# A change to a kernel

A Trainium2 kernel in raw Bass. Each change is traced through the code before it is run; then its result is given, and at the end why.

## The inputs

From the reference program:

~~~python
D_MODEL = 1024
BATCH = 1
SEQ = 512
DEPTH = 2
N_MEM = 256
D_MIX = D_MODEL
D_RWKV = D_MIX // 2
RW_HEAD = 64
RW_HEADS = D_RWKV // RW_HEAD
RW_W_RANK = 64
RW_A_RANK = 64
RW_G_RANK = 128
RW_V_RANK = 32
RW_SPLITS = [D_RWKV, 2 * D_RWKV, 3 * D_RWKV, 3 * D_RWKV + RW_W_RANK, 3 * D_RWKV + RW_W_RANK + RW_A_RANK]
RW_COLS = 3 * D_RWKV + RW_W_RANK + RW_A_RANK + RW_G_RANK
D_S5 = D_MIX - D_RWKV
S5_CH = 16
S5_GROUPS = D_S5 // S5_CH
S5_STATE = 64
D_IN = RW_COLS + D_S5
XA_HEADS = 4
XA_HEAD = D_MODEL // XA_HEADS
PEER_HEADS = 8
PEER_NKEYS = 128
PEER_N = PEER_NKEYS * PEER_NKEYS
PEER_DQ = 256
PEER_DHALF = PEER_DQ // 2
PEER_TOPK = 16
PEER_BLOCK = 128
RMS_EPS = 1e-6
GN_EPS = 64e-5
kernel_name = 'hybrid_rwkv7_s5_peer_memxattn'
~~~

The reference program's inputs, by name, type and shape:

~~~text
x: float32 [1, 512, 1024]
mem: float32 [1, 256, 1024]
norm_mix: float32 [2, 1024]
w_in: float32 [2, 1024, 2304]
rw_mu: float32 [2, 1792]
rw_w0: float32 [2, 512]
rw_w2: float32 [2, 64, 512]
rw_a0: float32 [2, 512]
rw_a2: float32 [2, 64, 512]
rw_g2: float32 [2, 128, 512]
rw_kk: float32 [2, 512]
rw_ka: float32 [2, 512]
rw_rk: float32 [2, 8, 64]
rw_v0: float32 [1, 512]
rw_v1: float32 [1, 1024, 32]
rw_v2: float32 [1, 32, 512]
rw_lnx_g: float32 [2, 512]
rw_lnx_b: float32 [2, 512]
s5_a_re: float32 [2, 32, 64]
s5_a_im: float32 [2, 32, 64]
s5_log_dt: float32 [2, 32]
s5_b_re: float32 [2, 32, 64, 16]
s5_b_im: float32 [2, 32, 64, 16]
s5_c_re: float32 [2, 32, 16, 64]
s5_c_im: float32 [2, 32, 16, 64]
s5_d: float32 [2, 512]
s5_glu_w: float32 [2, 512, 512]
s5_glu_b: float32 [2, 512]
s5_out_g: float32 [2, 512]
w_out: float32 [2, 1024, 1024]
norm_xa: float32 [2, 1024]
norm_mem: float32 [2, 1024]
xa_wq: float32 [2, 1024, 1024]
xa_wk: float32 [2, 1024, 1024]
xa_wv: float32 [2, 1024, 1024]
xa_wo: float32 [2, 1024, 1024]
norm_ffn: float32 [2, 1024]
peer_wq: float32 [2, 1024, 2048]
peer_keys: float32 [2, 8, 2, 128, 128]
peer_u: float32 [2, 16384, 1024]
peer_v: float32 [2, 16384, 1024]
norm_final: float32 [1024]
~~~

## The kernel

This version passes the check below. Parts that the changes do not touch are left out, as marked.

~~~python
import math
from contextlib import ExitStack
import concourse.bass as bass
from concourse import mybir
F32 = mybir.dt.float32
BF16 = mybir.dt.bfloat16
F32R = mybir.dt.float32r
ALU = mybir.AluOpType
ACT = mybir.ActivationFunctionType
AX = mybir.AxisListType
P = 128
D = 1024
KD = D // P
T = 512
# ... lines 15 to 29 left out
PH, NKEY, TOPK = 8, 128, 16
HALF_KEYS = NKEY // 2
RMS_EPS, GN_EPS = 1e-6, 64e-5
# ... lines 33 to 49 left out
        self.sem, self.base, self.n = sem, 0, 0
    def at(self, n):
        return self.base + n
    def passed(self, n):
        self.base += n
class Program:
    def __init__(self, nc, ctx, dram):
        self.nc, self.ctx, self.dram, self.known = nc, ctx, dram, {}
        self.c, self.made = {}, 0
        self.xT = self.vec = None
    def counts(self, name):
        if name not in self.known:
            self.known[name] = Signal(self.ctx.enter_context(self.nc.semaphore(name)))
            self.known[name].base = int(name in FREEING)
        return self.known[name]
    def sbuf(self, name, shape, dt):
        self.made += 1
        return self.nc.sbuf_tensor(f"{name}_{self.made}", shape, dt)
# ... lines 68 to 71 left out
    def link(ins):
        s.n += 1
        ins.then_inc(s.sem, 1)
        engine.wait_ge(s.sem, s.n)
    return link
def constants(pg):
    nc, c = pg.nc, pg.c
    made = pg.counts("constants_made")
    pool_step = pg.counts("pool_step")
    with nc.Block() as block:
        @block.gpsimd
        def _(pool):
# ... lines 84 to 116 left out
            pool.iota(c["ramp"][:, :], pattern=[[1, NKEY]], base=0, channel_multiplier=0,
                      allow_small_or_imprecise_dtypes=True).then_inc(made.sem, 1)
            pool.wait_ge(made.sem, made.at(1))
        @block.sync
        def _(sp):
            sp.dma_start(pg.xT[:, :, :], pg.dram["xT"]).then_inc(pg.counts("x_loaded").sem, 16)
            sp.wait_ge(pg.counts("x_loaded").sem, 16)
    made.passed(1)
def norm(pg, src, gain, dst, n):
    nc = pg.nc
    squared, summed, meaned, rooted = (pg.counts(s) for s in ("norm_squared", "norm_summed", "norm_meaned", "norm_rooted"))
    vec_step = pg.counts("vec_step")
    with ExitStack() as ctx:
        sq = ctx.enter_context(pg.sbuf("norm_sq", [P, KD, n], F32))
        root = ctx.enter_context(pg.sbuf("norm_root", [P, n], F32))
        rstd = ctx.enter_context(pg.sbuf("norm_rstd", [P, n], F32))
        ps = ctx.enter_context(pg.psum("norm_ps", [P, n], F32))
        block = ctx.enter_context(nc.Block())
        @block.scalar
        def _(act):
            for k in range(KD):
                act.activation(sq[:, k, :], src[:, k, :], ACT.Square).then_inc(squared.sem, 1)
            act.wait_ge(meaned.sem, meaned.at(1))
            act.activation(root[:, :], rstd[:, :], ACT.Sqrt).then_inc(rooted.sem, 1)
        @block.tensor
        def _(pe):
            for k in range(KD):
                pe.wait_ge(squared.sem, squared.at(k + 1))
                last = pe.matmul(ps[:, :], pg.c["ones"][:, :], sq[:, k, :], start=(k == 0), stop=(k == KD - 1))
            last.then_inc(summed.sem, 1)
        @block.vector
        def _(dve):
            link = linker(dve, vec_step)
            dve.wait_ge(summed.sem, summed.at(1))
            dve.tensor_scalar(rstd[:, :], ps[:, :], 1.0 / D, RMS_EPS, ALU.mult, ALU.add).then_inc(meaned.sem, 1)
            dve.wait_ge(rooted.sem, rooted.at(1))
            link(dve.reciprocal(rstd[:, :], root[:, :]))
            for k in range(KD):
                last = dve.scalar_tensor_tensor(out=dst[:, k, :], in0=src[:, k, :], scalar=gain[:, k:k + 1],
                                                in1=rstd[:, :], op0=ALU.mult, op1=ALU.mult)
            link(last)
# ... lines 158 to 160 left out
def split_high(act, out, value):
    return act.activation(out, value, ACT.Copy)
def split_low(dve, out, value, high):
    return dve.tensor_tensor(out, value, high.bitcast(F32), ALU.subtract)
# ... lines 165 to 169 left out
def project(pg, weights, tiles, kt, rhs, n, dest, add=False, parts=None):
# ... lines 171 to 174 left out
    summed = [pg.counts(f"proj_summed{b}") for b in range(2)]
    taken = [pg.counts(f"proj_taken{b}") for b in range(2)]
    rhs_high, rhs_low = pg.counts("rhs_high_made"), pg.counts("rhs_low_made")
    turns = tiles // 2
    with ExitStack() as ctx:
        def buf(name, shape, dt=F32R):
            return ctx.enter_context(pg.sbuf(name, shape, dt))
# ... lines 182 to 184 left out
        ps = [ctx.enter_context(pg.psum(f"proj_ps{b}", [P, n], F32)) for b in range(2)]
        block = ctx.enter_context(nc.Block())
        tile = lambda i, b: dest[:, bass.ds(i * 2 + b, 1), :].rearrange("p a n -> p (a n)")
        @block.sync
        def _(sp):
            with sp.Fori(0, turns) as i:
                for b in range(2):
                    sp.wait_ge(low_made[b].sem, low_made[b].at(0) + i)
                    sp.dma_start(w[b][:, :, :], weights[bass.ds(i * 2 + b, 1), :, :].rearrange("a p (k n) -> p (a k) n", n=P)) \
                        .then_inc(loaded[b].sem, 16)
        @block.tensor
        def _(pe):
            with pe.Fori(0, turns) as i:
                for b in range(2):
                    pe.wait_ge(low_made[b].sem, low_made[b].at(1) + i)
                    pe.wait_ge(taken[b].sem, taken[b].at(0) + i)
                    for k in range(kt):
                        if not parts:
                            pe.wait_ge(rhs_low.sem, rhs_low.at(k + 1))
                        last = product(pe, ps[b][:, :], (wh[b][:, k, :], wl[b][:, k, :]), (rh[:, k, :], rl[:, k, :]),
                                       k == 0, k == kt - 1)
                    last.then_inc(summed[b].sem, 1)
        @block.vector
        def _(dve):
            def rhs_lows(some):
                for k in some:
                    dve.wait_ge(rhs_high.sem, rhs_high.at(k + 1))
                    split_low(dve, rl[:, k, :], rhs[:, k, :], rh[:, k, :]).then_inc(rhs_low.sem, 1)
            def weights_low(b, i):
                dve.wait_ge(high_made[b].sem, high_made[b].at(1) + i)
                split_low(dve, wl[b][:, :, :], w[b][:, :, :], wh[b][:, :, :]).then_inc(low_made[b].sem, 1)
            def take(b, i):
                dve.wait_ge(summed[b].sem, summed[b].at(1) + i)
                dve.tensor_tensor(tile(i, b), tile(i, b), ps[b][:, :], ALU.add).then_inc(taken[b].sem, 1)
# ... lines 219 to 233 left out
        def _(act):
            for b in range(2):
                for k in range(b * kt // 2, 0 if parts else (b + 1) * kt // 2):
                    split_high(act, rh[:, k, :], rhs[:, k, :]).then_inc(rhs_high.sem, 1)
                act.wait_ge(loaded[b].sem, loaded[b].at(16))
                split_high(act, wh[b][:, :, :], w[b][:, :, :]).then_inc(high_made[b].sem, 1)
            def weights_high(b, i):
                act.wait_ge(loaded[b].sem, loaded[b].at(16) + i * 16)
                act.wait_ge(summed[b].sem, summed[b].at(0) + i)
                split_high(act, wh[b][:, :, :], w[b][:, :, :]).then_inc(high_made[b].sem, 1)
            def take(b, i):
                act.wait_ge(summed[b].sem, summed[b].at(1) + i)
                act.activation(tile(i, b), ps[b][:, :], ACT.Copy).then_inc(taken[b].sem, 1)
# ... lines 247 to 260 left out
def vec(pg, name):
    n = {"mu": RW_TILES}.get(name, KD if name.startswith("norm") else KH)
    return pg.vec[:, VEC[name]:VEC[name] + n]
def load_vectors(pg, layer):
    loaded = pg.counts("vectors_loaded")
    with pg.nc.Block() as block:
        @block.sync
        def _(sp):
            sp.dma_start(pg.vec[:, :], pg.dram["vec"][layer]).then_inc(loaded.sem, 16)
            sp.wait_ge(loaded.sem, loaded.at(16))
# ... lines 271 to 273 left out
    def buf(own, name, shape):
        return own.enter_context(pg.sbuf(name, shape, F32))
# ... lines 276 to 302 left out
    vec_step = pg.counts("vec_step")
# ... lines 304 to 306 left out
        block = ctx.enter_context(nc.Block())
# ... lines 308 to 310 left out
        def _(pool):
            pool.memset(zb[:, :, 0:1], 0.0).then_inc(cleared.sem, 1)
        @block.scalar
        def _(act):
            act.activation(mixT[:, KH:KD, :], zb[:, RW_TILES:IN_TILES, 1:T + 1], ACT.Copy).then_inc(moved.sem, 1)
        @block.vector
        def _(dve):
            link = linker(dve, vec_step)
            dve.wait_ge(cleared.sem, cleared.at(1))
            for i in range(RW_TILES):
                link(dve.tensor_tensor(diff[i % 2][:, :], zb[:, i, 0:T], zb[:, i, 1:T + 1], ALU.subtract))
                link(dve.scalar_tensor_tensor(out=places[i], in0=diff[i % 2][:, :], scalar=mu[:, i:i + 1],
                                              in1=zb[:, i, 1:T + 1], op0=ALU.mult, op1=ALU.add))
            if layer == 0:
                link(dve.tensor_copy(pg.v_first[:, :, :], v[:, :, :]))
    cleared.passed(1)
    moved.passed(1)
def rwkv_prepare(pg, layer, rk, wag, h, r, mixT):
# ... lines 329 to 333 left out
    low, low_taken = pg.counts("lora_summed"), pg.counts("lora_taken")
# ... lines 335 to 337 left out
    vec_step, act_step = pg.counts("vec_step"), pg.counts("act_step")
    kinds = (["v"] if layer else []) + ["w", "a", "g"]
    with ExitStack() as ctx:
        def buf(name, shape):
            return ctx.enter_context(pg.sbuf(name, shape, F32))
# ... lines 343 to 346 left out
        ps = [ctx.enter_context(pg.psum(f"prep_ps{b}", [P, T], F32)) for b in range(8)]
        block = ctx.enter_context(nc.Block())
        loads = 5 if layer else 3
        @block.sync
        def _(sp):
            sp.dma_start(wa[0:64], dram["w2"][layer]).then_inc(small_loaded.sem, 16)
            sp.dma_start(wa[64:128], dram["a2"][layer]).then_inc(small_loaded.sem, 16)
            sp.dma_start(g2, dram["g2"][layer]).then_inc(small_loaded.sem, 16)
            if layer:
                sp.dma_start(v1, dram["v1"][layer - 1]).then_inc(small_loaded.sem, 16)
                sp.dma_start(v2, dram["v2"][layer - 1]).then_inc(small_loaded.sem, 16)
        @block.tensor
        def _(pe):
# ... lines 360 to 366 left out
            for m in range(4 * len(kinds)):
# ... lines 368 to 373 left out
                pe.matmul(ps[m % 4][:, :], lhs, rhs, start=True, stop=True).then_inc(low.sem, 1)
# ... lines 375 to 383 left out
        def _(act):
# ... lines 385 to 390 left out
            for m in range(4 * len(kinds)):
                kind, t = kinds[m // 4], m % 4
                act.wait_ge(low.sem, low.at(m + 1))
                if kind == "g":
                    act.activation(gate[:, t, :], ps[m % 4][:, :], ACT.Copy).then_inc(low_taken.sem, 1)
                else:
                    out, bias = {"v": (e, "v0"), "w": (lw, "w0"), "a": (av, "a0")}[kind]
                    act.activation(out[:, t, :], ps[m % 4][:, :], ACT.Sigmoid,
                                   bias=vec(pg, bias)[:, t:t + 1]).then_inc(low_taken.sem, 1)
            act.wait_ge(kk_made.sem, kk_made.at(1))
            for t in range(KH):
                act.activation(e[:, t, :], kk[:, t, :], ACT.Square).then_inc(kk_squared.sem, 1)
# ... lines 403 to 465 left out
    for s in (low, low_taken):
# ... lines 467 to 484 left out
def rwkv_chunks(pg, r, st):
# ... lines 486 to 488 left out
    cleared, vec_step = pg.counts("chunk_cleared"), pg.counts("vec_step")
    with ExitStack() as ctx:
        def buf(name, shape):
            return [ctx.enter_context(pg.sbuf(f"{name}{g}", shape, F32)) for g in range(2)]
        tok = buf("tok", [P, 2, 4, P])
        gram = buf("gram", [P, 4, 3, P])
        low = buf("low", [P, 4, P])
# ... lines 496 to 498 left out
        ps = [ctx.enter_context(pg.psum(f"chunk_ps{b}", [P, 4, P], F32)) for b in range(8)]
        own = [[ps[b] for b in (0, 1, 2, 6)], [ps[b] for b in (3, 4, 5, 7)]]
        block = ctx.enter_context(nc.Block())
# ... lines 502 to 504 left out
        def _(pool):
            pool.memset(st["f"][:, :, :, :], 0.0).then_inc(cleared.sem, 1)
            pool.memset(st["hh"][:, :, :, :], 0.0).then_inc(cleared.sem, 1)
        @block.tensor
        def _(pe):
            for tb in range(TB):
# ... lines 511 to 540 left out
                for lv in range(1, LEVELS + 1):
                    for g in range(2):
                        vector(g, V_OUTER(lv - 1) if lv > 1 else V_LOW)
                        for u in range(4):
                            last = pe.matmul(own[g][0][:, u, :], low[g][:, u, :], invT[g][:, u, :], start=True, stop=True)
# ... lines 546 to 591 left out
        def _(dve):
            link = linker(dve, vec_step)
            four = lambda x: x.rearrange("p (a n) -> p a n", a=1).to_broadcast([P, 4, P])
            for tb in range(TB):
                def await_sum(g, n):
                    dve.wait_ge(done[g].sem, done[g].at(tb * BATCHES + n))
                for g in range(2):
# ... lines 599 to 606 left out
                    for u in range(4):
                        last = dve.tensor_tensor(low[g][:, u, :], ps[6 + u % 2][:, u // 2, :], c["lower_mask"][:, :], ALU.mult)
                    link(last)
                    link(dve.tensor_tensor(inv[g][:, :, :], low[g][:, :, :], four(c["level0_lower"][:, :]), ALU.mult))
# ... lines 611 to 675 left out
def rwkv_states(pg, st):
# ... lines 677 to 679 left out
    with ExitStack() as ctx:
        ps = [ctx.enter_context(pg.psum(f"state_ps{b}", [P, KH, P], F32)) for b in range(2)]
        yps = [ctx.enter_context(pg.psum(f"state_yps{t}", [P, T], F32)) for t in range(KH)]
        block = ctx.enter_context(nc.Block())
# ... lines 684 to 698 left out
        def _(dve):
            for n in range(1, NCH):
                dve.wait_ge(moved.sem, moved.at(n))
                dve.tensor_tensor(st["hh"][:, n, :, :], st["hh"][:, n, :, :], ps[n % 2][:, :, :], ALU.add) \
                    .then_inc(stepped.sem, 1)
            dve.wait_ge(y_summed.sem, y_summed.at(1))
            for t in range(KH):
                last = dve.tensor_tensor(st["y"][:, t, CH:T], st["y"][:, t, CH:T], yps[t][:, CH:T], ALU.add)
            last.then_inc(y_taken.sem, 1)
# ... lines 708 to 711 left out
def rwkv_finish(pg, r, st, mixT):
    nc, y, v = pg.nc, st["y"], st["rq"]
    summed, squared, rooted = pg.counts("gn_summed"), pg.counts("gn_squared"), pg.counts("gn_rooted")
    centred, varied = pg.counts("gn_centred"), pg.counts("gn_varied")
    vec_step = pg.counts("vec_step")
    with ExitStack() as ctx:
        ps = [ctx.enter_context(pg.psum(f"gn_ps{b}", [P, T], F32)) for b in range(8)]
        block = ctx.enter_context(nc.Block())
        @block.tensor
        def _(pe):
            for t in range(KH):
                last = pe.matmul(ps[t][:, :], pg.c["head_ones"][:, :], y[:, t, :], start=True, stop=True)
            last.then_inc(summed.sem, 1)
            pe.wait_ge(squared.sem, squared.at(1))
            for t in range(KH):
                last = pe.matmul(ps[4 + t][:, :], pg.c["head_ones"][:, :], v[:, t, :], start=True, stop=True)
            last.then_inc(summed.sem, 1)
        @block.scalar
        def _(act):
            act.wait_ge(centred.sem, centred.at(1))
            act.activation(v[:, :, :], y[:, :, :], ACT.Square).then_inc(squared.sem, 1)
            act.wait_ge(varied.sem, varied.at(1))
            act.activation(v[:, :, :], v[:, :, :], ACT.Sqrt).then_inc(rooted.sem, 1)
        @block.vector
        def _(dve):
            link = linker(dve, vec_step)
            dve.wait_ge(summed.sem, summed.at(1))
# ... lines 739 to 743 left out
            dve.wait_ge(summed.sem, summed.at(2))
# ... lines 745 to 748 left out
            dve.wait_ge(rooted.sem, rooted.at(1))
            link(dve.reciprocal(v[:, :, :], v[:, :, :]))
            link(dve.tensor_tensor(y[:, :, :], y[:, :, :], v[:, :, :], ALU.mult))
            for t in range(KH):
                last = dve.tensor_scalar(y[:, t, :], y[:, t, :], vec(pg, "lnx_g")[:, t:t + 1],
                                         vec(pg, "lnx_b")[:, t:t + 1], ALU.mult, ALU.add)
# ... lines 755 to 757 left out
    summed.passed(2)
    for s in (squared, rooted, centred, varied):
        s.passed(1)
def s5(pg, layer, mixT):
    nc = pg.nc
    with ExitStack() as whole:
        def buf(own, name, shape):
            return own.enter_context(pg.sbuf(name, shape, F32))
        yT = mixT[:, KH:KD, :]
        own = whole.enter_context(ExitStack())
# ... lines 768 to 774 left out
        glu = buf(whole, "s5_glu", [P, KH, T])
        project(pg, pg.dram["glu_w"][layer], KH, KH, yT, T, glu)
        s5_gate(pg, yT, glu, mixT)
def s5_tables(pg, layer, s):
# ... lines 779 to 783 left out
    tapped, vec_step, pool_step = pg.counts("s5_tapped"), pg.counts("vec_step"), pg.counts("pool_step")
    taps_cleared = pg.counts("s5_taps_cleared")
    with ExitStack() as ctx:
        def buf(name, shape):
            return ctx.enter_context(pg.sbuf(name, shape, F32))
# ... lines 789 to 797 left out
        ps = [ctx.enter_context(pg.psum(f"s5t_ps{b}", [P, 4, P], F32)) for b in range(8)]
        block = ctx.enter_context(nc.Block())
        @block.sync
        def _(sp):
            for x, n in ((are, "s5_are"), (aim, "s5_aim"), (dt, "s5_dt")):
                sp.dma_start(x, dram[n][layer]).then_inc(loaded.sem, 16)
            sp.wait_ge(cleared.sem, cleared.at(2))
            for raw, names in ((b_raw, ("s5_bre", "s5_bim")), (c_raw, ("s5_cre", "s5_cim"))):
                for part, n in enumerate(names):
                    view = dram[n][layer].rearrange("(q g) p c -> g p q c", g=2)
                    for g in range(2):
                        sp.dma_start(raw[64 * g:64 * g + 64, part, :, 16 * g:16 * g + 16], view[g]).then_inc(loaded.sem, 16)
# ... lines 810 to 863 left out
        def _(dve):
# ... lines 865 to 897 left out
            link(dve.reciprocal(den, den))
# ... lines 899 to 970 left out
def s5_run(pg, layer, s, mixT, yT):
# ... lines 972 to 976 left out
    cleared, vec_step = pg.counts("s5_state_cleared"), pg.counts("vec_step")
    with ExitStack() as ctx:
        def buf(name, shape):
            return ctx.enter_context(pg.sbuf(name, shape, F32))
        rot, sc, x = buf("s5_rot_in", [P, 2, S5_PAIRS, SN]), buf("s5_scan", [P, 2, S5_PAIRS, SN]), buf("s5_x", [P, 2, S5_PAIRS, SN + 1])
        tmp = buf("s5_tmp", [P, 2, S5_PAIRS, SN])
        with ExitStack() as one:
            sps = [one.enter_context(pg.psum(f"s5s_ps{b}", [P, 4, 2, SN], F32)) for b in range(4)]
            yps = [one.enter_context(pg.psum(f"s5y_ps{b}", [P, SN, SC], F32)) for b in range(4)]
            block = one.enter_context(nc.Block())
            @block.gpsimd
            def _(pool):
                pool.memset(x[:, :, :, 0:1], 0.0).then_inc(cleared.sem, 1)
# ... lines 990 to 1014 left out
            def _(dve):
# ... lines 1016 to 1041 left out
                for t in range(4):
                    dve.wait_ge(y_in.sem, y_in.at(t + 1))
                    dve.scalar_tensor_tensor(out=yT[:, t, :], in0=uT[:, t, :], scalar=vec(pg, "s5_d")[:, t:t + 1],
# ... lines 1045 to 1047 left out
            def _(act):
                for t in range(4):
                    act.wait_ge(skipped.sem, skipped.at(t + 1))
                    act.activation(yT[:, t, :], yT[:, t, :], ACT.Gelu_apprx_tanh).then_inc(gelued.sem, 1)
    for a, k in ((s_in, 1), (x_made, 1), (y_in, 4), (skipped, 4), (gelued, 4), (cleared, 1)):
        a.passed(k)
def s5_gate(pg, yT, glu, mixT):
    nc = pg.nc
    gated, multiplied, squared, summed = (pg.counts(n) for n in ("glu_gated", "glu_multiplied", "glu_squared", "glu_summed"))
    meaned, rooted, vec_step = pg.counts("glu_meaned"), pg.counts("glu_rooted"), pg.counts("vec_step")
    with ExitStack() as ctx:
        rstd = ctx.enter_context(pg.sbuf("glu_rstd", [P, T], F32))
        ps = ctx.enter_context(pg.psum("glu_ps", [P, T], F32))
        block = ctx.enter_context(nc.Block())
        @block.scalar
        def _(act):
            for t in range(KH):
                act.activation(glu[:, t, :], glu[:, t, :], ACT.Sigmoid, bias=vec(pg, "glu_b")[:, t:t + 1]) \
                    .then_inc(gated.sem, 1)
            for t in range(KH):
                act.wait_ge(multiplied.sem, multiplied.at(t + 1))
                act.activation(glu[:, t, :], yT[:, t, :], ACT.Square).then_inc(squared.sem, 1)
            act.wait_ge(meaned.sem, meaned.at(1))
            act.activation(rstd[:, :], rstd[:, :], ACT.Sqrt).then_inc(rooted.sem, 1)
        @block.tensor
        def _(pe):
            for t in range(KH):
                pe.wait_ge(squared.sem, squared.at(t + 1))
                last = pe.matmul(ps[:, :], pg.c["ones"][:, :], glu[:, t, :], start=(t == 0), stop=(t == KH - 1))
            last.then_inc(summed.sem, 1)
        @block.vector
        def _(dve):
# ... lines 1080 to 1083 left out
            dve.wait_ge(summed.sem, summed.at(1))
            dve.tensor_scalar(rstd[:, :], ps[:, :], 1.0 / D_HALF, RMS_EPS, ALU.mult, ALU.add).then_inc(meaned.sem, 1)
            dve.wait_ge(rooted.sem, rooted.at(1))
            link(dve.reciprocal(rstd[:, :], rstd[:, :]))
            for t in range(KH):
                last = dve.scalar_tensor_tensor(out=mixT[:, KH + t, :], in0=yT[:, t, :],
                                                scalar=vec(pg, "out_g")[:, t:t + 1], in1=rstd[:, :],
                                                op0=ALU.mult, op1=ALU.mult)
            link(last)
    for a, k in ((gated, KH), (multiplied, KH), (squared, KH), (summed, 1), (meaned, 1), (rooted, 1)):
        a.passed(k)
def cross_attention(pg, layer):
    nc, dram = pg.nc, pg.dram
    loaded = pg.counts("mem_loaded")
    def buf(own, name, shape):
        return own.enter_context(pg.sbuf(name, shape, F32))
    with ExitStack() as whole:
        v = buf(whole, "xa_v", [P, 2, D])
        kT, qT, h = buf(whole, "xa_k", [P, KD, N_MEM]), buf(whole, "xa_q", [P, KD, T]), buf(whole, "xa_h", [P, KD, T])
        with ExitStack() as own:
            mem, mh = buf(own, "mem", [P, KD, N_MEM]), buf(own, "mem_h", [P, KD, N_MEM])
            with nc.Block() as block:
                @block.sync
                def _(sp):
                    sp.dma_start(mem[:, :, :], dram["memT"]).then_inc(loaded.sem, 16)
                    sp.wait_ge(loaded.sem, loaded.at(16))
            loaded.passed(16)
            norm(pg, mem, vec(pg, "norm_mem"), mh, N_MEM)
            project(pg, dram["xa_wk"][layer], KD, KD, mh, N_MEM, kT)
            memory_values(pg, layer, mh, v)
        norm(pg, pg.xT, vec(pg, "norm_xa"), h, T)
        project(pg, dram["xa_wq"][layer], KD, KD, h, T, qT)
        attend(pg, qT, kT, v, h)
        project(pg, dram["xa_wo"][layer], KD, KD, h, T, pg.xT, add=True)
def memory_values(pg, layer, mh, v):
    nc = pg.nc
    loaded, summed, taken = pg.counts("wv_loaded"), pg.counts("v_summed"), pg.counts("v_taken")
    with ExitStack() as ctx:
        w = ctx.enter_context(pg.sbuf("xa_wv", [P, KD, D], F32))
        ps = [ctx.enter_context(pg.psum(f"v_ps{b}", [P, T], F32)) for b in range(4)]
        block = ctx.enter_context(nc.Block())
        @block.sync
        def _(sp):
            sp.dma_start(w[:, :, :], pg.dram["xa_wv"][layer]).then_inc(loaded.sem, 16)
        @block.tensor
        def _(pe):
            pe.wait_ge(loaded.sem, loaded.at(16))
            for m in range(2):
                for half in range(2):
                    for k in range(KD):
                        last = pe.matmul(ps[2 * m + half][:, :], mh[:, k, m * P:(m + 1) * P],
                                         w[:, k, half * T:(half + 1) * T], start=(k == 0), stop=(k == KD - 1))
                    last.then_inc(summed.sem, 1)
        @block.scalar
        def _(act):
            for m in range(2):
                for half in range(2):
                    act.wait_ge(summed.sem, summed.at(2 * m + half + 1))
                    act.activation(v[:, m, half * T:(half + 1) * T], ps[2 * m + half][:, :], ACT.Copy) \
                        .then_inc(taken.sem, 1)
    loaded.passed(16)
    summed.passed(4)
    taken.passed(4)
def attend(pg, qT, kT, v, oT):
# ... lines 1148 to 1151 left out
    mixed, mix_taken, vec_step = pg.counts("xa_mixed"), pg.counts("xa_mix_taken"), pg.counts("vec_step")
    units = [(hd, tb) for hd in range(XA_HEADS) for tb in range(TB)]
    n = len(units)
    with ExitStack() as ctx:
        def buf(name, shape):
            return ctx.enter_context(pg.sbuf(name, shape, F32))
# ... lines 1158 to 1162 left out
        block = ctx.enter_context(nc.Block())
# ... lines 1164 to 1194 left out
        def _(dve):
# ... lines 1196 to 1201 left out
            for i, (hd, tb) in enumerate(units):
# ... lines 1203 to 1205 left out
                link(dve.reciprocal(stats[:, 2, i:i + 1], stats[:, 1, i:i + 1]))
# ... lines 1207 to 1234 left out
NRAW, NSPLIT, NPS = 3, 3, 2
UPS_HEAD, UPS_BRIDGE = 8, 6
GROUP = 16
GROUPS = T // GROUP
SPILL = 32
SLAB = 16
SLABS = NKEY // SLAB
# ... lines 1242 to 1244 left out
def stream_order():
    order = [("q", 0), ("q", 1)]
    up = 0
    for hd in range(PH):
# ... lines 1249 to 1252 left out
    order += [("u", e) for e in range(up, NKEY)]
    return order
STREAM = stream_order()
UPS = len(STREAM)
BRIDGE = 2 + (PH - 1) * (UPS_HEAD + 2) + UPS_HEAD
# ... lines 1258 to 1288 stand in the diff
    summed, taken = pg.counts("tile_summed"), pg.counts("tile_taken")
    act_stored, act_loaded = ([pg.counts(f"act_{n}{b}") for b in range(2)] for n in ("stored", "loaded"))
    gates_stored, slab_loaded = ([pg.counts(f"gates_{n}{b}") for b in range(2)] for n in ("stored", "loaded"))
    keys_loaded = pg.counts("keys_loaded")
    scored, score_taken, searched = pg.counts("key_scored"), pg.counts("key_score_taken"), pg.counts("key_searched")
    shifted, exped, found = pg.counts("top_shifted"), pg.counts("top_exped"), pg.counts("route_found")
    flipped, flip_taken = pg.counts("route_flipped"), pg.counts("route_flip_taken")
# ... lines 1296 to 1306 stand in the diff
        route = buf("route", [P, 3, T])
        acts_in, mixed = ([buf(f"{n}{b}", [P, T]) for b in range(2)] for n in ("act_in", "weighed"))
        gh, gl = ([buf(f"gate_{n}{b}", [P, T], F32R) for b in range(NSPLIT)] for n in ("high", "low"))
        with ExitStack() as own:
            keys = buf("keys", [P, 2 * PH, NKEY], own=own)
            q = buf("queries", [P, 2, 2, T], own=own)
            sc = buf("key_scores", [P, 2, TB, 2, NKEY], own=own)
            rest = buf("key_rest", [P, 4, 2 * NKEY], own=own)
            top, at = buf("key_top", [P, TB, 2, TOPK], own=own), buf("key_at", [P, TB, 2, TOPK], U32, own=own)
            atf, cand = buf("key_atf", [P, TB, 2, TOPK], own=own), buf("cand", [P, TB, TOPK, TOPK], own=own)
            best, pos = buf("best", [P, TB, PH * TOPK], own=own), buf("pos", [P, TB, TOPK], U32, own=own)
# ... lines 1318 to 1320 left out
            chosen, total = buf("chosen", [P, TB, 3, PH * TOPK], own=own), buf("total", [P, TB * PH, 1], own=own)
        with ExitStack() as own:
            one = [buf(f"onehot{b}", [P, GROUP, NKEY], own=own) for b in range(2)]
# ... lines 1324 to 1329 stand in the diff
        block = ctx.enter_context(nc.Block())
        @block.sync
        def _(sp):
            def load(m):
                if m >= NRAW:
                    sp.wait_ge(low_made.sem, low_made.at(m - NRAW + 1))
                kind, i = STREAM[m] if m < UPS else ("v", m - UPS)
                source = queries[i] if kind == "q" else tables[int(kind == "v")][i]
                sp.dma_start(raw[m % NRAW][:, :], source).then_inc(loaded[m % NRAW].sem, 16)
            def store(m):
                kind, e = STREAM[m]
                if kind == "u":
                    sp.wait_ge(taken.sem, taken.at(m + 1))
                    sp.dma_start(acts[e], up[e % 2][:, :]).then_inc(act_stored[e % 2].sem, 16)
            def store_gates(n):
                sp.wait_ge(gates_taken.sem, gates_taken.at(8 * (n + 1)))
                sp.dma_start(gates[n], spill[n % 2][:, :, :]).then_inc(gates_stored[n % 2].sem, 16)
            def load_slab(s):
                if s >= 2:
                    sp.wait_ge(weighed.sem, weighed.at(SLAB * (s - 1)))
                else:
                    for b in range(2):
                        sp.wait_ge(gates_stored[b].sem, gates_stored[b].at(16 * (T // SPILL // 2)))
                sp.dma_start(slabs[s % 2][:, :, :], gates[:, :, s * SLAB:(s + 1) * SLAB, :].rearrange("g p k t -> p g (k t)")) \
                    .then_inc(slab_loaded[s % 2].sem, 16)
# ... lines 1355 to 1384 stand in the diff
            def tile(m):
                pe.wait_ge(low_made.sem, low_made.at(m + 1))
# ... lines 1387 to 1397 stand in the diff
                for tb in range(TB):
                    for x in range(2):
                        last = pe.matmul(sps[hd % 2][tb // 2][:, tb % 2, x, :], q[:, hd % 2, x, tb * P:(tb + 1) * P],
                                         keys[:, 2 * hd + x, :], start=True, stop=True)
                last.then_inc(scored.sem, 1)
            def spread_gates(g):
                pe.wait_ge(onehots_made.sem, onehots_made.at(g + 1))
                for c in range(GROUP // 4):
                    n = g * (GROUP // 4) + c
                    if n >= GBANKS:
                        pe.wait_ge(gates_taken.sem, gates_taken.at(n - GBANKS + 1))
                    for t in range(4):
# ... lines 1410 to 1416 stand in the diff
            for hd in range(PH):
                if hd == 0:
# ... lines 1419 to 1434 left out
            for g in range(GROUPS):
                for m in range(GROUP_AT[g], GROUP_AT[g + 1]):
                    tile(m)
                spread_gates(g)
            for m in range(GROUP_AT[GROUPS], UPS):
                tile(m)
            for e in range(NKEY):
                m = UPS + e
# ... lines 1443 to 1450 stand in the diff
                last.then_inc(summed.sem, 1)
        @block.scalar
        def _(act):
            def high(m):
                act.wait_ge(loaded[m % NRAW].sem, loaded[m % NRAW].at(16 * (m // NRAW + 1)))
                if m >= NSPLIT:
                    act.wait_ge(summed.sem, summed.at(m - NSPLIT + 1))
                if m >= UPS:
                    act.wait_ge(weighed.sem, weighed.at(m - UPS + 1))
                    split_high(act, gh[m % NSPLIT][:, :], mixed[m % 2][:, :])
                split_high(act, wh[m % NSPLIT][:, :], raw[m % NRAW][:, :]).then_inc(high_made.sem, 1)
            def take(m):
                kind, i = STREAM[m]
                act.wait_ge(summed.sem, summed.at(m + 1))
                if kind == "q":
# ... lines 1466 to 1468 left out
                    act.activation(q[:, hd % 2, x, :], ps[m % NPS][:, :], ACT.Copy).then_inc(taken.sem, 1)
                else:
                    if i >= 2:
                        act.wait_ge(act_stored[i % 2].sem, act_stored[i % 2].at(16 * (i // 2)))
                    act.activation(up[i % 2][:, :], ps[m % NPS][:, :], ACT.Gelu_apprx_tanh).then_inc(taken.sem, 1)
            def step(m):
                take(m)
                if m + NSPLIT < UPS:
                    high(m + NSPLIT)
# ... lines 1478 to 1483 left out
            def take_gates(g):
                for c in range(GROUP // 4):
# ... lines 1486 to 1488 left out
                    if n % 8 == 0 and tg >= 2:
                        act.wait_ge(gates_stored[tg % 2].sem, gates_stored[tg % 2].at(16 * (tg // 2)))
# ... lines 1491 to 1498 stand in the diff
            for hd in range(PH):
                if hd == 0:
# ... lines 1501 to 1517 left out
            for g in range(GROUPS):
                for m in range(GROUP_AT[g], GROUP_AT[g + 1]):
                    step(m)
                take_gates(g)
            for m in range(GROUP_AT[GROUPS], UPS):
                step(m)
            for m in range(UPS, UPS + NKEY):
                high(m)
        @block.vector
        def _(dve):
            link = linker(dve, vec_step)
            done = [0]
            def lows(n):
                for m in range(done[0], min(done[0] + n, UPS)):
                    dve.wait_ge(high_made.sem, high_made.at(m + 1))
                    split_low(dve, wl[m % NSPLIT][:, :], raw[m % NRAW][:, :], wh[m % NSPLIT][:, :]).then_inc(low_made.sem, 1)
                    done[0] = m + 1
            def top16(some):
# ... lines 1536 to 1542 left out
                lows(1)
# ... lines 1544 to 1552 left out
            def search(hd):
                own = slice(hd * TOPK, (hd + 1) * TOPK)
                dve.wait_ge(score_taken.sem, score_taken.at(2 * hd + 2))
                for two_tb in range(2):
                    top16([(sc[:, hd % 2, tb, x, :], rest[:, tb, x * NKEY:(x + 1) * NKEY], top[:, tb, x, :], at[:, tb, x, :])
                           for tb in (2 * two_tb, 2 * two_tb + 1) for x in range(2)])
                    lows(1)
# ... lines 1560 to 1564 left out
                lows(1)
                top16([(cand[:, tb, :, :].rearrange("p a b -> p (a b)"), rest[:, tb, :], best[:, tb, own], pos[:, tb, :])
                       for tb in range(TB)])
                lows(1)
# ... lines 1569 to 1577 left out
                lows(1)
# ... lines 1579 to 1582 left out
                lows(1)
# ... lines 1584 to 1586 left out
                lows(1)
            def make_onehots(g):
# ... lines 1589 to 1593 left out
                per_key = lambda j: route[:, j, t].rearrange("p (t k) -> p t k", k=1).to_broadcast([P, GROUP, NKEY])
                keys_at = pg.c["ramp"][:, :].rearrange("p (t k) -> p t k", t=1).to_broadcast([P, GROUP, NKEY])
                link(dve.tensor_tensor(same[:, :, :], keys_at, per_key(1), ALU.is_equal))
# ... lines 1597 to 1603 stand in the diff
            heads = best[:, :, :].rearrange("p t (h k) -> p (t h) k", k=TOPK)
            link(dve.tensor_copy(total[:, :, :], heads[:, :, 0:1]))
            link(dve.tensor_tensor(heads, heads, total[:, :, :].to_broadcast([P, TB * PH, TOPK]), ALU.subtract))
            dve.sem_inc(shifted.sem, 1)
            lows(2)
            dve.wait_ge(exped.sem, exped.at(1))
            link(dve.reduce_sum(total[:, :, :].rearrange("p h a -> p (h a)"), heads, AX.X))
            link(dve.reciprocal(total[:, :, :], total[:, :, :]))
            for tb in range(TB):
                last = dve.tensor_tensor(chosen[:, tb, 2, :].rearrange("p (h k) -> p h k", k=TOPK), heads[:, tb * PH:(tb + 1) * PH, :],
                                         total[:, tb * PH:(tb + 1) * PH, :].to_broadcast([P, PH, TOPK]), ALU.mult)
            last.then_inc(found.sem, 1)
# ... lines 1616 to 1624 stand in the diff
                dve.wait_ge(act_loaded[e % 2].sem, act_loaded[e % 2].at(16 * (e // 2 + 1)))
                dve.wait_ge(slab_loaded[s % 2].sem, slab_loaded[s % 2].at(16 * (s // 2 + 1)))
                by = lambda x: x.rearrange("p (g t) -> p g t", t=SPILL)
                dve.tensor_tensor(by(mixed[e % 2][:, :]), by(acts_in[e % 2][:, :]),
                                  slabs[s % 2][:, :, (e % SLAB) * SPILL:(e % SLAB + 1) * SPILL], ALU.mult).then_inc(weighed.sem, 1)
            weigh(0)
            for e in range(NKEY):
                m = UPS + e
                if e + 1 < NKEY:
# ... lines 1634 to 1638 left out
                split_low(dve, gl[m % NSPLIT][:, :], mixed[e % 2][:, :], gh[m % NSPLIT][:, :])
                split_low(dve, wl[m % NSPLIT][:, :], raw[m % NRAW][:, :], wh[m % NSPLIT][:, :]).then_inc(low_made.sem, 1)
            dve.wait_ge(summed.sem, summed.at(UPS + NKEY))
            for k in range(KD):
                last = dve.tensor_tensor(pg.xT[:, k, :], pg.xT[:, k, :], ps[k][:, :], ALU.add)
            last.then_inc(added.sem, 1)
            dve.wait_ge(added.sem, added.at(1))
    for m in range(UPS + NKEY):
        loaded[m % NRAW].passed(16)
# ... lines 1648 to 1654 stand in the diff
            s.passed(16 * NKEY // 2)
        gates_stored[b].passed(16 * T // SPILL // 2)
        slab_loaded[b].passed(16 * SLABS // 2)
def build(nc, dram, out):
    with ExitStack() as ctx:
        def keep(name, shape, dt=F32):
            return ctx.enter_context(nc.sbuf_tensor(name, shape, dt))
        pg = Program(nc, ctx, dram)
        pg.xT = keep("xT", [P, KD, T])
        pg.vec = keep("vec", [P, NVEC])
        pg.v_first = keep("v_first", [P, KH, T])
        for name, shape in (("ones", [P, P]), ("ident", [P, P]), ("head_ones", [P, P]), ("gram_mask", [P, 4, P]),
                            ("lower_mask", [P, P]), ("level_mask", [P, 6, P]), ("level0_lower", [P, P]),
                            ("chunk_keep", [P, T]), ("ramp", [P, NKEY])):
            pg.c[name] = keep(name, shape)
        constants(pg)
        for layer in range(DEPTH):
# ... lines 1672 to 1675 left out
        with ExitStack() as own:
            yT = own.enter_context(pg.sbuf("yT", [P, KD, T], F32))
            norm(pg, pg.xT, vec(pg, "norm_final"), yT, T)
            stored = pg.counts("out_stored")
            with nc.Block() as block:
                @block.sync
                def _(sp):
                    sp.dma_start(out, yT[:, :, :]).then_inc(stored.sem, 16)
                    sp.wait_ge(stored.sem, stored.at(16))
def kernel(**inputs):
# ... lines 1686 to 1690 left out
    def tiles(w):
        n, k, m = w.shape
        return w.reshape(n, k // P, P, m // P, P).transpose(0, 3, 2, 1, 4).reshape(n, m // P, P, k)
    def rows(w):
        s = w.shape
        w = w.reshape(*s[:-2], s[-2] // P, P, s[-1])
        return np.moveaxis(w, -2, -3)
    def columns(v):
        return v.reshape(v.shape[0], -1, P).transpose(0, 2, 1)
    per_layer = {
        "norm_mix": a["norm_mix"], "norm_xa": a["norm_xa"], "norm_mem": a["norm_mem"], "norm_ffn": a["norm_ffn"],
        "norm_final": np.broadcast_to(a["norm_final"], (L, D)), "mu": a["rw_mu"], "w0": a["rw_w0"], "a0": a["rw_a0"],
# ... lines 1703 to 1707 left out
    def experts(w):
        return w.reshape(L, NKEY, NKEY, D).transpose(0, 2, 1, 3)
    arrays = {
        "xT": rows(a["x"][0].T), "memT": rows(a["mem"][0].T),
        "vec": np.concatenate([columns(per_layer[n]) for n in VEC], axis=2),
# ... lines 1713 to 1722 left out
        "peer_keys": a["peer_keys"].reshape(L, 2 * PH, NKEY, P).transpose(0, 3, 1, 2),
        "peer_u": experts(a["peer_u"]).reshape(L, NKEY, NKEY, KD, P).transpose(0, 1, 4, 3, 2).reshape(L, NKEY, P, D),
# ... lines 1725 to 1728 left out
    for name, v in arrays.items():
        v = np.ascontiguousarray(v)
        sent[f"in_{name}"] = v
        dram[name] = nc.dram_tensor(f"in_{name}", v.shape, mybir.dt.from_np(v.dtype), kind="ExternalInput").ap()
    out = nc.dram_tensor("out", (P, KD, T), F32, kind="ExternalOutput").ap()
    dram["acts"] = nc.dram_tensor("acts", (NKEY, P, T), F32, kind="Internal").ap()
    dram["gates"] = nc.dram_tensor("gates", (T // SPILL, P, NKEY, SPILL), F32, kind="Internal").ap()
# ... lines 1736 to 1738 left out
    return y.transpose(1, 0, 2).reshape(D, T).T.reshape(1, T, D)
~~~

## The check

Each version is built for the chip and then run in the instruction-level simulator with its race detector on. The run must end, and the outputs must be finite and agree with the reference within bounds. A version can fail by a data race, a semaphore race, a deadlock, NaN or inf, wrong values, a read of memory that it has not written, or a refusal by the build. The simulator fills memory that was never written with NaN and refuses most reads of bytes that still belong to an earlier tile.

## Change 1, to the kernel above

~~~diff
--- before.py
+++ after.py
@@ -1258,31 +1258,6 @@
 GROUP_AT = [BRIDGE + UPS_BRIDGE + sum(UPS_GROUP(i) for i in range(g)) for g in range(GROUPS + 1)]
 def peer(pg, layer):
     nc = pg.nc
-    def buf(own, name, shape, dt=F32):
-        return own.enter_context(pg.sbuf(name, shape, dt))
-    with ExitStack() as whole:
-        h_high, h_low = (buf(whole, n, [P, KD, T], F32R) for n in ("peer_h_high", "peer_h_low"))
-        with ExitStack() as own:
-            h = buf(own, "peer_h", [P, KD, T])
-            norm(pg, pg.xT, vec(pg, "norm_ffn"), h, T)
-            split_rhs(pg, h, h_high, h_low)
-        peer_experts(pg, layer, h_high, h_low)
-def split_rhs(pg, h, high, low):
-    made, left = pg.counts("h_high_made"), pg.counts("h_low_made")
-    with pg.nc.Block() as block:
-        @block.scalar
-        def _(act):
-            for k in range(KD):
-                split_high(act, high[:, k, :], h[:, k, :]).then_inc(made.sem, 1)
-        @block.vector
-        def _(dve):
-            for k in range(KD):
-                dve.wait_ge(made.sem, made.at(k + 1))
-                split_low(dve, low[:, k, :], h[:, k, :], high[:, k, :]).then_inc(left.sem, 1)
-    made.passed(KD)
-    left.passed(KD)
-def peer_experts(pg, layer, h_high, h_low):
-    nc = pg.nc
     U32 = mybir.dt.uint32
     loaded = [pg.counts(f"tile_loaded{b}") for b in range(NRAW)]
     high_made, low_made = pg.counts("tile_high_made"), pg.counts("tile_low_made")
@@ -1296,11 +1271,14 @@
     onehots_made, spread, gates_taken = pg.counts("onehots_made"), pg.counts("gates_spread"), pg.counts("gates_taken")
     weighed, added = pg.counts("up_weighed"), pg.counts("down_added")
     vec_step = pg.counts("vec_step")
+    squared, meaned, rooted, squares_summed = (pg.counts(f"norm_{n}") for n in ("squared", "meaned", "rooted", "summed"))
+    h_scaled, h_high_made, h_low_made = pg.counts("h_scaled"), pg.counts("h_high_made"), pg.counts("h_low_made")
     queries, tables = pg.dram["peer_wq"][layer], (pg.dram["peer_u"][layer], pg.dram["peer_v"][layer])
     acts, gates = pg.dram["acts"], pg.dram["gates"]
     with ExitStack() as ctx:
         def buf(name, shape, dt=F32, own=ctx):
             return own.enter_context(pg.sbuf(name, shape, dt))
+        h_high, h_low = (buf(n, [P, KD, T], F32R) for n in ("peer_h_high", "peer_h_low"))
         raw = [buf(f"tile{b}", [P, D]) for b in range(NRAW)]
         wh, wl = ([buf(f"tile_{n}{b}", [P, D], F32R) for b in range(NSPLIT)] for n in ("high", "low"))
         up = [buf(f"up_act{b}", [P, T]) for b in range(2)]
@@ -1324,6 +1302,10 @@
             same = buf("same", [P, GROUP, NKEY], own=own)
             two = [buf(f"onehot_gates{b}", [P, GROUP, NKEY], own=own) for b in range(2)]
             spill = [buf(f"gates_out{b}", [P, NKEY, SPILL], own=own) for b in range(2)]
+        with ExitStack() as own:
+            h, sq = buf("peer_h", [P, KD, T], own=own), buf("peer_sq", [P, KD, T], own=own)
+            root, rstd = buf("peer_root", [P, T], own=own), buf("peer_rstd", [P, T], own=own)
+        gain = vec(pg, "norm_ffn")
         slabs = [buf(f"gates_in{b}", [P, T // SPILL, SLAB * SPILL]) for b in range(2)]
         ps = [ctx.enter_context(pg.psum(f"peer_ps{b}", [P, T], F32)) for b in range(KD)]
         sps = [[ps[2 + 2 * b + x][:, :].rearrange("p (t x n) -> p t x n", t=2, x=2) for x in range(2)] for b in range(2)]
@@ -1355,30 +1337,30 @@
             def load_act(e):
                 if e >= 2:
                     sp.wait_ge(weighed.sem, weighed.at(e - 1))
-                else:
-                    for b in range(2):
-                        sp.wait_ge(act_stored[b].sem, act_stored[b].at(16 * (NKEY // 2)))
+                sp.wait_ge(act_stored[e % 2].sem, act_stored[e % 2].at(16 * (e // 2 + 1)))
                 sp.dma_start(acts_in[e % 2][:, :], acts[e]).then_inc(act_loaded[e % 2].sem, 16)
             late = 6
             gates_at = {GROUP_AT[2 * n + 2] + late: n for n in range(T // SPILL)}
-            for m in range(UPS):
+            for m in range(UPS + NRAW):
                 load(m)
                 if m == 1:
                     sp.dma_start(keys[:, :, :], pg.dram["peer_keys"][layer]).then_inc(keys_loaded.sem, 16)
-                if m >= late:
+                if late <= m < UPS:
                     store(m - late)
                 if m in gates_at:
                     store_gates(gates_at[m])
-            for n in range(T // SPILL):
-                if GROUP_AT[2 * n + 2] + late >= UPS:
-                    store_gates(n)
-            load_slab(0)
+                    if gates_at[m] == T // SPILL - 1:
+                        load_slab(0)
+                        load_act(0)
+                        load_act(1)
             for m in range(UPS - late, UPS):
                 store(m)
-            for e in range(NKEY):
-                load(UPS + e)
+            load_slab(1)
+            for e in range(2, NKEY):
+                if e + 1 >= NRAW and e + 1 < NKEY:
+                    load(UPS + e + 1)
                 load_act(e)
-                if e % SLAB == 4 and e // SLAB + 1 < SLABS:
+                if e % SLAB == 4 and 2 <= e // SLAB + 1 < SLABS:
                     load_slab(e // SLAB + 1)
         @block.tensor
         def _(pe):
@@ -1387,11 +1369,15 @@
                 if m >= NPS:
                     pe.wait_ge(taken.sem, taken.at(m - NPS + 1))
                 for k in range(KD):
+                    if m == 0:
+                        pe.wait_ge(h_low_made.sem, h_low_made.at(k + 1))
                     w = slice(k * P, (k + 1) * P)
                     last = product(pe, ps[m % NPS][:, :], (wh[m % NSPLIT][:, w], wl[m % NSPLIT][:, w]),
                                    (h_high[:, k, :], h_low[:, k, :]), k == 0, k == KD - 1)
                 last.then_inc(summed.sem, 1)
             def score(hd):
+                if hd == 0:
+                    pe.wait_ge(keys_loaded.sem, keys_loaded.at(16))
                 pe.wait_ge(taken.sem, taken.at(STREAM.index(("q", 2 * hd + 1)) + 1))
                 if hd >= 2:
                     pe.wait_ge(score_taken.sem, score_taken.at(2 * (hd - 1)))
@@ -1410,7 +1396,10 @@
                         last = pe.matmul(ps[2 + n % GBANKS][:, t * NKEY:(t + 1) * NKEY], one[g % 2][:, 4 * c + t, :],
                                          two[g % 2][:, 4 * c + t, :], start=True, stop=True)
                     last.then_inc(spread.sem, 1)
-            pe.wait_ge(keys_loaded.sem, keys_loaded.at(16))
+            for k in range(KD):
+                pe.wait_ge(squared.sem, squared.at(k + 1))
+                last = pe.matmul(ps[KD - 1][:, :], pg.c["ones"][:, :], sq[:, k, :], start=(k == 0), stop=(k == KD - 1))
+            last.then_inc(squares_summed.sem, 1)
             tile(0)
             tile(1)
             m = 2
@@ -1443,8 +1432,9 @@
                 pe.wait_ge(low_made.sem, low_made.at(m + 1))
                 if e == 0:
                     pe.wait_ge(gates_taken.sem, gates_taken.at(T // 4))
-                    pe.wait_ge(taken.sem, taken.at(UPS))
-                for k in range(KD):
+                for k in (2, 3, 4, 5, 6, 7, 0, 1):
+                    if e == 0 and k == 0:
+                        pe.wait_ge(taken.sem, taken.at(UPS))
                     w = slice(k * P, (k + 1) * P)
                     last = product(pe, ps[k][:, :], (wh[m % NSPLIT][:, w], wl[m % NSPLIT][:, w]),
                                    (gh[m % NSPLIT][:, :], gl[m % NSPLIT][:, :]), e == 0, e == NKEY - 1)
@@ -1491,8 +1481,16 @@
                     act.activation(spill[tg % 2][:, :, 4 * (n % 8):4 * (n % 8) + 4],
                                    ps[2 + n % GBANKS][:, :].rearrange("p (t k) -> p k t", k=NKEY), ACT.Copy) \
                         .then_inc(gates_taken.sem, 1)
-            for m in range(NSPLIT):
+            for k in range(KD):
+                act.activation(sq[:, k, :], pg.xT[:, k, :], ACT.Square).then_inc(squared.sem, 1)
+            for m in range(2):
                 high(m)
+            act.wait_ge(meaned.sem, meaned.at(1))
+            act.activation(root[:, :], rstd[:, :], ACT.Sqrt).then_inc(rooted.sem, 1)
+            high(2)
+            for k in range(KD):
+                act.wait_ge(h_scaled.sem, h_scaled.at(k + 1))
+                split_high(act, h_high[:, k, :], h[:, k, :]).then_inc(h_high_made.sem, 1)
             step(0)
             step(1)
             m = 2
@@ -1597,7 +1595,23 @@
                 dve.tensor_tensor(one[g % 2][:, :, :], keys_at, per_key(0), ALU.is_equal)
                 last = dve.tensor_tensor(two[g % 2][:, :, :], same[:, :, :], per_key(2), ALU.mult)
                 last.then_inc(onehots_made.sem, 1)
-            lows(NSPLIT)
+            lows(1)
+            dve.wait_ge(squares_summed.sem, squares_summed.at(1))
+            dve.tensor_scalar(rstd[:, :], ps[KD - 1][:, :], 1.0 / D, RMS_EPS, ALU.mult, ALU.add).then_inc(meaned.sem, 1)
+            lows(1)
+            dve.wait_ge(rooted.sem, rooted.at(1))
+            link(dve.reciprocal(rstd[:, :], root[:, :]))
+            def h_left(k):
+                dve.wait_ge(h_high_made.sem, h_high_made.at(k + 1))
+                split_low(dve, h_low[:, k, :], h[:, k, :], h_high[:, k, :]).then_inc(h_low_made.sem, 1)
+            for k in range(KD):
+                dve.scalar_tensor_tensor(out=h[:, k, :], in0=pg.xT[:, k, :], scalar=gain[:, k:k + 1], in1=rstd[:, :],
+                                         op0=ALU.mult, op1=ALU.mult).then_inc(h_scaled.sem, 1)
+                if k >= 2:
+                    h_left(k - 2)
+            h_left(KD - 2)
+            h_left(KD - 1)
+            lows(1)
             for hd in range(PH):
                 search(hd)
                 lows(BRIDGE + 1 - (PH - 1 - hd) * (UPS_HEAD + 2) - done[0])
@@ -1616,9 +1630,11 @@
             lows(1)
             dve.wait_ge(flip_taken.sem, flip_taken.at(TB))
             lows(2)
+            make_onehots(0)
             for g in range(GROUPS):
+                if g + 1 < GROUPS:
+                    make_onehots(g + 1)
                 lows(UPS_GROUP(g))
-                make_onehots(g)
             lows(UPS)
             def weigh(e):
                 s = e // SLAB
@@ -1648,7 +1664,8 @@
     for s, n in ((high_made, UPS + NKEY), (low_made, UPS + NKEY), (summed, UPS + NKEY), (taken, UPS), (keys_loaded, 16),
                  (scored, PH), (score_taken, 2 * PH), (searched, PH), (shifted, 1), (exped, 1), (found, 1), (flipped, TB),
                  (flip_taken, TB), (onehots_made, GROUPS), (spread, T // 4), (gates_taken, T // 4), (weighed, NKEY),
-                 (added, 1)):
+                 (added, 1), (squared, KD), (meaned, 1), (rooted, 1), (squares_summed, 1), (h_scaled, KD), (h_high_made, KD),
+                 (h_low_made, KD)):
         s.passed(n)
     for b in range(2):
         for s in (act_stored[b], act_loaded[b]):
~~~

### Trace

1. Hunks in order.
   - `peer` loses `split_rhs` and the separate `norm` call, and becomes one function. This removes two or more block boundaries.
   - It adds the norm semaphores, `h_scaled`, `h_high_made` and `h_low_made`. `h_high` and `h_low` (16 KiB each per partition) are now made in `ctx`.
   - A third `with ExitStack() as own:` makes `peer_h` (16 KiB), `peer_sq` (16 KiB), `peer_root` and `peer_rstd` (2 KiB each). `gain` is added.
   - Sync queue: `load_act` waits per entry, the loads of `UPS..UPS+2` join the first loop, `load_slab(0)`, `load_act(0)` and `load_act(1)` move up, and the fallback for late gates goes.
   - Tensor: `h_low_made` waits in tile 0, the `keys_loaded` wait moves into `score(0)`, the ones-matmul goes to `ps[7]`, and the down bank order becomes 2..7, 0, 1.
   - Scalar: the squares, a `Sqrt`, then the high parts of `h`.
   - Vector: the norm arithmetic, `h`, and its low parts; one-hots are made one group earlier.
   - Semaphore bookkeeping is extended.

2. Norm chain by hand. ACT squares k=0..7 from `pg.xT` into `sq`, and `squared` goes from base to base+8. PE waits `squared.at(k + 1)`, accumulates into `ps[7]` with start at k=0, and `squares_summed` rises by 1. DVE does `lows(1)`, which needs `high_made` 1; ACT issues `high(0)` and `high(1)` straight after the squares, so this is met. Then `rstd` is written from `ps[KD - 1]`, and `meaned` rises. ACT waits for it, takes the root, and `rooted` rises. DVE takes the reciprocal into `rstd` through `link`, so the scaled multiply reads finished data. ACT's read of `rstd` is over by `rooted`. The chain has no cycle.

3. Chain for `h`. At k=0, DVE writes `h[:,0,:]` and `h_scaled` reaches 1; ACT writes `h_high[:,0,:]`. At k=2, `h_left(0)` waits `h_high_made.at(1)`. The last two are `h_left(6)` and `h_left(7)`. ACT's earlier `high(2)` needs only `loaded[2]`, since m=2 is below `NSPLIT`. PE tile 0 waits `h_low_made.at(k + 1)` for each k, which follows `h_high_made`. Later tiles follow tile 0 on the same queue. No cycle here either. `h_low` and `h_high` have a writer before the first read.

4. Where do `h` and `sq` live? `buf(..., own=own)` enters the tensor in an inner `ExitStack`, and that stack closes before the next buffers are made. The three inner stacks are opened one after another with no `ctx` allocation printed between them, and `slabs` follows. The sizes show that bytes must be shared. The first stack's printed buffers are keys 8, queries 8, scores 8, rest 4, `cand` 4, `chosen` 6, `best` 2 KiB and small ones, about 42 KiB. The second is 16 + 8 + 16 + 32 = 72 KiB. The third is 36 KiB. `slabs` is 2 × 32 = 64 KiB. Those four add to over 210 KiB before the 94 KiB or so of `ctx` buffers, against the roughly 208 KiB usable that the Trainium skill gives under "SBUF — State Buffer". So the freed bytes are reused, and every stack starts at the same offset, call it X.

5. Map from X. First stack: `keys` [X, X+8K), `queries` [X+8K, X+16K), `key_scores` [X+16K, X+24K). Third stack: `peer_h` [X, X+16K), `peer_sq` [X+16K, X+32K). So `h[:, 0..3, :]` (2 KiB each) are the bytes of `keys`, and `h[:, 4..7, :]` those of `queries`.

6. Is `queries` against `h` ordered? `take(0)` on ACT writes `q[:, 0, 0, :]` after `summed.at(1)`. Tile 0 reaches `summed` only after `h_low_made.at(8)`, which comes after every DVE read of `h`, and ACT's reads come before through `h_high_made`. `key_scores` against `sq`: PE's reads of `sq` precede tile 0 on its queue and `squares_summed` gates the rest of the chain. Both are ordered.

7. Is `keys` against `h` ordered? The Sync loop does `load(0)`, then at m=1 `load(1)` and `sp.dma_start(keys[:, :, :], pg.dram["peer_keys"][layer]).then_inc(keys_loaded.sem, 16)`. `load` waits only `if m >= NRAW:` with NRAW = 3, so this DMA has no wait inside the block. It writes [X, X+8K). DVE writes `h[:, 0..3, :]` into the same bytes after `high_made`, `squares_summed` and `rooted`. None of these depends on `keys_loaded`: `high_made` depends on `loaded[0]` and `loaded[1]`, the rest on squares of `xT`. The only wait on `keys_loaded` printed is now in `score(0)` on PE, after tiles 0 and 1. No chain goes from DMA completion to DVE's first writes of `h`, nor from DVE's last read of `h` to the DMA issue. The loads behind `loaded[0]` and `loaded[1]` are issued before the `keys` DMA, so these two say nothing of `keys`.

8. Consequence. The DMA write of `keys` and the DVE writes of `h[:,0..2,:]` are unordered. Whichever lands last, one side is spoiled: the DMA landing early leaves `keys` holding `h` when `score` reads it, and landing in the middle corrupts `h`. In the earlier text `h` was freed and its block ended before `peer_experts` opened, so the removed block carried that order.

9. Remaining places: down order. At e=0 banks 2..7 start after `gates_taken.at(T // 4)`, and banks 0 and 1 after `taken.at(UPS)`, placed at k==0 with 1 following it. Each bank still has `start` at e==0. Closed. `ps[7]` in the norm is read by DVE before `h`, while later writers of bank 7 come after tile 0, which needs `h_low_made`. Closed.

10. `load_act(e)`: act e needs its store; `act_stored[e % 2]` at 16·(e//2+1) is the count for store e, and `take` of e+2 waits the count of store e before reusing `up`, so stores of one parity do not overlap. For e=2 the weighed count 1 frees `acts_in[0]`. The weight loads: `load(UPS + e + 1)` starts at e=2 with UPS+3, following UPS..UPS+2 already loaded. Closed.

11. Slabs: `load_slab(0)` waits both `gates_stored` totals, which follow every `gates_taken` and so every read of the one-hots. Whether `gates_at` reaches the last group before m = UPS+NRAW depends on `UPS_GROUP`, which is left out; the fallback loop is gone, so this one stays open.

12. One-hots a group early: `make_onehots(g + 1)` reuses slot (g+1)%2; its waits are left out. A `spread` of group g-1 needs only low parts already issued, so no cycle shows.

13. Weighing: the fault of step 7 is met in the first instructions of `peer`, in layer 0, on every schedule, and a vector-clock check needs no unlucky timing to see it. Wrong scores would follow later, but the unordered pair comes first. The open gate-store point of step 11 would come after it. The forecast is a data race on the bytes shared by `keys` and `peer_h`.

Verdict before the run: it fails with a data race (chance of passing: 4 in 100).

### Result

The version failed with a data race.

~~~text
RaceCondition: Single-core race (core 0)
WRITE(peer_h_245) without proper synchronization with prior op WRITE(keys_220) that updates keys_loaded to 16, but this WRITE only waited on keys_loaded >= 0. The prior op is SDMA packets on HWDGE queue of SP (qSPDynamicHW) engines 0,1,2,3,4,5,6,7,8,9,10,11,12,13,14,15 (#74 on engine 0).
Prior Instruction I-5675 :  SP DMACopy out=[dt.float32@keys_220_set:[[2048, 128], [1, 2048]]] in=[dt.float32@in_peer_keys_set:[[2048, 128], [1, 2048]]] queue=qSPDynamicHW mode=Copy oob_is_err=True cce_op=AluOpType.bypass single_packet=False ant_dge_precooked=True  update:S[keys_loaded]+=16
Current Instruction I-16475 : DVE TensorScalarPtr wait:S[vec_step]>=340 out=[dt.float32@peer_h_245_set:[[4096, 128], [1, 512]]] in=[dt.float32@xT_set:[[4096, 128], [1, 512]], dt.float32@vec_set+24:[[98, 128], [1, 1]], dt.float32@peer_rstd_248_set:[[512, 128], [1, 512]]] op0=AluOpType.mult reverse0=False op1=AluOpType.mult reverse1=False apply_transpose=False is_tensor_scalar_addr=False is_scalar_tensor_tensor=True is_tensor_tensor_scan=False negate_second_output=False  update:S[h_scaled]++1
~~~

## Trying a fix

Step 7 found it: keys_220's DMA, raising keys_loaded to 16, lacks order with DVE's peer_h_245 write, which waited for 0. The repair needs `h_low_made` at KD before that DMA, after `load(2)`, which `high(2)` needs. `load(UPS + 2)` likewise needs store 138 issued earlier.

~~~diff
--- before.py
+++ after.py
@@ -1344,7 +1344,8 @@
             for m in range(UPS + NRAW):
                 load(m)
-                if m == 1:
+                if m == 2:
+                    sp.wait_ge(h_low_made.sem, h_low_made.at(KD))
                     sp.dma_start(keys[:, :, :], pg.dram["peer_keys"][layer]).then_inc(keys_loaded.sem, 16)
-                if late <= m < UPS:
+                if m >= late:
                     store(m - late)
                 if m in gates_at:
@@ -1354,5 +1355,5 @@
                         load_act(0)
                         load_act(1)
-            for m in range(UPS - late, UPS):
+            for m in range(UPS + NRAW - late, UPS):
                 store(m)
             load_slab(1)
~~~

All eight low parts follow every read of `h`, so the keys write is ordered; tiles 0 to 2 are loaded before the wait. With UPS 144, `load(146)` needs `high(143)`, behind `take(140)`, which needs store 138; stores now continue through the extra loads, avoiding that hidden deadlock. The left-out `UPS_GROUP` remains the main risk: the last gate store must fall before load 147. Chance of passing: 77 in 100.

The patched version passed the check.

The pass confirms that the wait and the longer store loop suffice together; the patched version was not run on a chip. It cures the race, giving up the overlap of the keys load with the norm; `load(3)` queues behind the wait too. "tiles 0 to 2 are loaded before the wait": their loads are only issued before it. "The repair needs `h_low_made` at KD" asks for more than the bytes do: by the map of step 5 `keys` shares only `h[:, 0..3, :]`, so a wait for 4 would order it (not run). No run tested the store hunk alone. The forecast's doubt about `UPS_GROUP` rested on left-out lines.

## Why change 1 failed

The deciding rule is from the Trainium skill's "DMA: Bandwidth & Descriptors": only the full completion semaphore says that a DMA's data has landed. A load into bytes still in use must be issued only after their last use, by a wait or by any other path that orders it. Before the change, the `norm` and `split_rhs` blocks finished with `h` before `peer_experts` issued the keys load. A chip would be harmed if the load wrote any shared byte before the last use of `h` there (not run).

The trace in hindsight. Step 7 decided it, on the byte map of step 5.

Step 4: "94 KiB or so": the printed `ctx` buffers other than `slabs` add to 98 KiB.

Step 10: "already loaded. Closed": `load(146)` waits for `low_made` 144. That needs `high(143)`, which follows `take(140)`, whose i = 124 needs `store(138)`, placed after the loop. By the printed lines this is a second fault, a deadlock; no run showed it, as the race stopped the first run and the patched version issues that store inside the loop.

Steps 11 and 12 rested on left-out lines. The pass, with those lines unchanged, settles them for the check.

To carry over. When a removed block lets a load run beside earlier work, map the addresses of scoped buffers and require an order, for instance by semaphores or (for an engine's use) by a block's end, from the last earlier use of those bytes to the load, and, for instance by semaphores, from its completion to their next use. When loads are moved ahead of stores on one queue, follow each load's wait back to any store that it needs.
